# A change to a kernel

A Trainium2 kernel in raw Bass. Each change is traced through the code before it is run; then its result is given, and at the end why.

## The inputs

From the reference program:

~~~python
D_MODEL = 1024
BATCH = 1
SEQ = 256
DEPTH = 2
D_FF = 2816
RWKV_HEADS = 8
RWKV_HEAD_DIM = 64
RWKV_WIDTH = RWKV_HEADS * RWKV_HEAD_DIM
RWKV_DECAY_RANK = 32
RWKV_A_RANK = 32
RWKV_GATE_RANK = 96
MLSTM_HEADS = 4
MLSTM_HEAD_DIM = 128
MLSTM_WIDTH = MLSTM_HEADS * MLSTM_HEAD_DIM
MLSTM_CONV = 4
MLSTM_CHUNK = 128
RWKV_COLS = 3 * RWKV_WIDTH + RWKV_DECAY_RANK + RWKV_A_RANK + RWKV_GATE_RANK
MLSTM_COLS = 4 * MLSTM_WIDTH + 2 * MLSTM_HEADS
GATE_COLS = 2 * D_MODEL
N_IN = RWKV_COLS + MLSTM_COLS + GATE_COLS
RMS_EPS = 1e-6
RWKV_GN_EPS = 64e-5
MLSTM_NORM_EPS = 1e-5
L2_EPS = 1e-12
kernel_name = 'hybrid_rwkv7_mlstm_macaron_adaln'
~~~

The reference program's inputs, by name, type and shape:

~~~text
x: float32 [1, 256, 1024]
c: float32 [1, 1024]
ada_w: float32 [2, 1024, 9216]
ada_b: float32 [2, 9216]
norm_g: float32 [2, 3, 1024]
ffn_w_in: float32 [2, 2, 1024, 5632]
ffn_w_out: float32 [2, 2, 2816, 1024]
mix_w_in: float32 [2, 1024, 5800]
rwkv_mu: float32 [2, 1696]
rwkv_w0: float32 [2, 512]
rwkv_w_up: float32 [2, 32, 512]
rwkv_a0: float32 [2, 512]
rwkv_a_up: float32 [2, 32, 512]
rwkv_g_up: float32 [2, 96, 512]
rwkv_k_k: float32 [2, 512]
rwkv_k_a: float32 [2, 512]
rwkv_r_k: float32 [2, 8, 64]
rwkv_ln_g: float32 [2, 512]
rwkv_ln_b: float32 [2, 512]
mlstm_conv_w: float32 [2, 4, 1024]
mlstm_conv_b: float32 [2, 1024]
mlstm_gate_b: float32 [2, 8]
mlstm_ln_g: float32 [2, 512]
branch_w_rwkv: float32 [2, 512, 1024]
branch_w_mlstm: float32 [2, 512, 1024]
mix_w_out: float32 [2, 1024, 1024]
final_g: float32 [1024]
~~~

## The kernel

This version passes the check below. Parts that the changes do not touch are left out, as marked.

~~~python
from contextlib import ExitStack
import numpy as np
import concourse.bass as bass
from concourse import mybir
F32 = mybir.dt.float32
ALU = mybir.AluOpType
ACT = mybir.ActivationFunctionType
AXX = mybir.AxisListType.X
P = 128
D = 1024
KT = D // P
T = 256
TT = T // P
DEPTH = 2
FF = 2816
NC = FF // P
SLOTS = 4
SLOT = 3 * D
ROUNDS = NC // SLOTS
TAIL = NC - ROUNDS * SLOTS
# ... lines 21 to 43 left out
WIDE = [max(at + w for _, w, at in block) for block in PROJ]
N_PROJ = len(PROJ)
U_GATES = NC + N_PROJ
U_BRANCH = U_GATES + KT
U_OUT = U_BRANCH + 4
N_MIX = N_PROJ + KT + 4 + 4
USES = NC + N_MIX + NC
FILL = [3] * NC + [len(b) for b in PROJ] + [2] * KT + [1] * 4 + [1] * 4 + [3] * NC
HELD_FROM, HELD_TO = NC + 4, U_BRANCH + 2
def ring_slots():
    slots, last, held, had = [], [-SLOTS + s for s in range(SLOTS)], [], []
    for u in range(DEPTH * USES):
        if u % USES == HELD_FROM:
            held.append(min(range(SLOTS), key=lambda s: last[s]))
            had.append(last[held[-1]])
        withheld = held[-1] if HELD_FROM <= u % USES < HELD_TO else None
        slot = min((s for s in range(SLOTS) if s != withheld), key=lambda s: last[s])
        slots.append((slot, last[slot]))
# ... lines 62 to 70 stand in the diff
               ("inverse 1 c", 4), ("uz 1", 2), ("y 1 a", 5), ("y 1 b", 4), ("y 1 c", 2), ("tail", 14))
GATE_BANK = (2, 3, 6, 7, 6, 7, 6, 7)
def gate_steps(place):
    first = 0
    for name, n in GATE_PLACES:
        if name == place:
            return range(first, first + n)
        first += n
# ... lines 79 to 92 left out
SEVEN_BEFORE = {}
for _l in range(DEPTH):
    for _half in range(2):
        for _c in range(NC):
# ... lines 97 to 112 left out
class Steps:
# ... lines 114 to 120 left out
    def step(self, label=None, layer=None):
        self.count += 1
        if label is not None:
            key = (self.layer if layer is None else layer, label)
            assert key not in self.labels, key
            self.labels[key] = self.count
        return self.sem, 1
    def close(self):
        self.numbers[self.name] = self.labels
    def at(self, l, label):
        if self.known is None:
            return self.sem, 1
        return self.sem, self.known[(l, label)]
    def last(self, l=None):
        return self.sem, self.count
def trunk(nc, numbers, x_in, c_in, ada_w, ada_b, norm_g, ffn_w_in, ffn_w_out, mix_w_in, rwkv_mu, rwkv_w0,
          rwkv_w_up, rwkv_a0, rwkv_a_up, rwkv_g_up, rwkv_k_k, rwkv_k_a, rwkv_r_k, rwkv_ln_g, rwkv_ln_b,
          conv_w, conv_b, gate_b, mlstm_ln_g, branch_r, branch_m, w_out, final_g, out):
    with ExitStack() as ctx:
# ... lines 140 to 227 left out
        sig_o = carve(4, T)
# ... lines 229 to 247 left out
        in_sums = view(ada_stage[:, :, :, :].rearrange("p a b c -> p (a b c)"), 2, 4, 4, P)
        in_t_sums = view(arena[:, 3072:5120], 4, 4, P)
        in_parts = view(xn[:, 1, 0:5 * P], 5, P)
# ... lines 251 to 256 left out
        ps = ctx.enter_context(nc.psum_tensor("ps", [P, 8, 512], F32))
        def quad(b):
            return view(ps[:, b, :], 4, P)
        def duo(b):
            return view(ps[:, b, :], 2, T)
        slot_full = [sem(f"slot_full{s}") for s in range(SLOTS)]
        slot_free = sem("slot_free")
# ... lines 264 to 279 left out
        PE = Steps("pe_done", numbers, sem("pe_done"))
        DV = Steps("dve_done", numbers, sem("dve_done"))
        AC = Steps("act_done", numbers, sem("act_done"))
        PO = Steps("pool_done", numbers, sem("pool_done"))
        def slot_of(l, use):
            return RING[l * USES + use][0]
        def t_sums_done(l, name):
            return 4 * (1 + [(None, "start"), (0, "mixer"), (0, "half 1"), (1, "mixer")].index((l, name)))
        def landed(l, use):
            u = l * USES + use
            return slot_full[RING[u][0]], 16 * sum(FILL[n % USES] for n in range(u + 1) if RING[n][0] == RING[u][0])
# ... lines 291 to 296 stand in the diff
            return ada_w[l, n * 512:n * 512 + 512, col:col + BLOCK].rearrange("(k p) n -> p k n", p=P)
        def base(c):
            return 4 + c if c < 2 else 6 - c % 2 * 2
        def units_summed(u):
# ... lines 301 to 305 left out
        def _(sp):
            def chunk(l, half, c):
                use = half * (NC + N_MIX) + c
                slot, col = slot_of(l, use), c * P
                if l or use >= SLOTS:
                    sp.wait_ge(*freed(l, use))
# ... lines 312 to 318 left out
            def ffn(l, half):
                for c in range(NC):
# ... lines 321 to 326 left out
            for l in range(DEPTH):
# ... lines 328 to 330 left out
                for b, pieces in enumerate(PROJ):
                    use = NC + b
                    sp.wait_ge(*freed(l, use))
                    dst = view(ring[:, slot_of(l, use), 0:8 * WIDE[b]], 8, WIDE[b])
                    for col, width, at in pieces:
                        sp.dma_start(dst[:, :, at:at + width], win[:, :, col:col + width])\
                          .then_inc(slot_full[slot_of(l, use)], 16)
                for ct in range(KT):
                    use = U_GATES + ct
                    slot = slot_of(l, use)
                    sp.wait_ge(*freed(l, use))
                    for n, col in enumerate((C_GR, C_GM)):
                        sp.dma_start(view(ring[:, slot, n * 1024:n * 1024 + 1024], 8, P),
                                     win[:, :, col + ct * P:col + ct * P + P]).then_inc(slot_full[slot], 16)
                for n in range(4):
                    use = U_BRANCH + n
                    slot, cols = slot_of(l, use), slice(n % 2 * 512, n % 2 * 512 + 512)
                    sp.wait_ge(*freed(l, use))
                    if use == HELD_TO:
# ... lines 350 to 353 left out
                for n in range(4):
                    use = U_OUT + n
                    slot = slot_of(l, use)
                    sp.wait_ge(*freed(l, use))
# ... lines 358 to 361 left out
            for t in range(TT):
                for n in range(2):
                    sp.wait_ge(*(AC if n else DV).at("end", f"out {t} {n}"))
# ... lines 365 to 368 left out
        def _(po):
# ... lines 370 to 428 left out
            for l in range(DEPTH):
                for half in range(2):
                    for n, (layer, col) in enumerate(ada_blocks(l, half)):
                        for h in range(UNITS):
                            u = (ADA_BEFORE[l, half] + n) * UNITS + h
                            po.wait_ge(ada_done, 4 * units_summed(u - 2))
                            if u == 4 * UNITS:
                                po.wait_ge(*landed(0, 2))
# ... lines 437 to 441 left out
        def _(ac):
            def act(out_, in_, func, label=None, **kw):
                nc.scalar.activation(out_, in_, func, **kw).then_inc(*AC.step(label))
# ... lines 445 to 462 left out
            def ffn(l, half, before):
                nc.scalar.preload_act_table(ACT.Silu)
                for c in range(NC):
                    n = (2 * l + half) * NC + c
                    if half and l + 1 < DEPTH and c == 2:
                        ac.wait_ge(*PE.at(l - 1 if l else None, "params next"))
# ... lines 469 to 479 left out
                    if seven(l, half, c):
                        ac.wait_ge(bank_ready, SEVEN_BEFORE[l, half, c] + 1)
                        nc.scalar.activation(parts[:, 7, :], ps[:, base(c), 0:P], ACT.Copy).then_inc(first_copied, 1)
# ... lines 483 to 490 left out
            def params_of(l, first=0, end=N_PARAM_DMAS):
# ... lines 492 to 517 left out
                for dst, src in params[first:end]:
                    ac.dma_start(dst, src).then_inc(params_full, 16)
            for t in range(TT):
                for n in range(2):
                    ac.wait_ge(*PE.at(None, f"x turned {t} {n}"))
                    act(x[:, 4 * n:4 * n + 4, t * P:t * P + P], quad(2 * t + n), ACT.Copy, f"x {t} {n}")
# ... lines 524 to 529 left out
            for n in range(2):
                ac.wait_ge(*PE.at(None, f"row {n}"))
                act(xn[0:1, n, 0:BLOCK], ps[0:1, n, :], ACT.Copy, f"row {n}")
            ac.wait_ge(*DV.at(None, "factors start"))
            modulated(None, "start")
            for l in range(DEPTH):
# ... lines 536 to 541 left out
                def raw_tiles(first, bank, label):
                    ac.wait_ge(*PE.at(l, label))
                    act(raw[:, first:first + 2, 1:T + 1], duo(bank), ACT.Copy, label)
                def conv_tiles(first, bank, label):
# ... lines 546 to 556 stand in the diff
                            ct = s // 16
                            ac.wait_ge(*PE.at(l, f"gates {ct}"))
                            act(branch_gates[:, ct], duo(GATE_BANK[ct]), ACT.Sigmoid, f"gates {ct}")
                def sigmoids(g):
                    ac.wait_ge(*PE.at(l, f"up w {g}"))
                    ac.wait_ge(*PE.at(l, f"up {g}"))
                    for n, (dst, rows) in enumerate(((sw, RB_W0), (aa, RB_A0))):
                        for q in range(2):
                            p = 2 * g + q
                            act(dst[:, q, :], duo(6 + n)[:, q, :], ACT.Sigmoid, f"sigmoids {g}" if n and q else None,
# ... lines 567 to 587 left out
                act(raw_g[:, 1:T + 1], ps[0:96, 1, 256:512], ACT.Copy, "low rank")
# ... lines 589 to 593 left out
                act(R[:, li, :], ps[0:4, 5, 0:256], ACT.Copy)
                act(R[:, fp, :], ps[0:4, 4, 0:256], ACT.Copy, "i f")
# ... lines 596 to 601 left out
                first_of("k 1")
# ... lines 603 to 608 left out
                act(low_g[:, :], low_g[:, :], ACT.Sigmoid, "low g")
# ... lines 610 to 617 left out
                first_of("q 1")
                decays(1)
                first_of("mk 0")
                first_of("mk 1")
# ... lines 622 to 626 left out
                act(sig_o[:, 0:2, :], duo(0), ACT.Sigmoid, "o 0")
                ac.wait_ge(*PE.at(l, "k turned"))
                for h in range(NH):
                    act(wk[:, h, :], quad(6)[:, h, :], ACT.Copy, "wk" if h == 3 else None,
                        scale=cols_m[:, 16 + h:17 + h])
# ... lines 632 to 639 stand in the diff
                gates("heads")
                for g in range(2):
                    if g:
                        gates("next")
                    gates(f"masks {g} a")
                    for name, dst, bank in (("v", v_tm, 0), ("a", az, 2), ("b", b_tm, 1), ("k", k_tm, 3)):
                        ac.wait_ge(*PE.at(l, f"turned {name} {g}"))
                        if name == "a":
                            act(az[:, :, 0:64], view(ps[:, bank, :], 8, 64), ACT.Copy, f"turned a {g}")
                        else:
                            act(dst[:, :, :, :], view(ps[:, bank, :], 2, 2, P), ACT.Copy, f"turned {name} {g}")
                    gates(f"masks {g} b")
                    def copy(label, dst, bank):
                        for n in range(2):
                            four = slice(4 * n, 4 * n + 4)
                            ac.wait_ge(*PE.at(l, f"{label} {g} {n}"))
                            act(dst[:, four, :], view(ps[:, 3 * n + bank, 0:256], 4, 64), ACT.Copy, f"{label} {g} {n}")
# ... lines 657 to 662 left out
                    act(az[:, :, 64:128], view(ps[:, 1, :], 8, 64), ACT.Copy, f"z0 {g}")
# ... lines 664 to 672 left out
                    for n in range(2):
                        ac.wait_ge(*PE.at(l, f"uz {g} {n}"))
                        act(uz[:, 4 * n:4 * n + 4, :], quad(3 * n), ACT.Copy, f"uz {g} {n}")
                    ac.wait_ge(*PE.at(l, f"h {g}"))
                    h_c = h_s.rearrange("p (q c) n -> p c q n", q=2)
                    act(h_c[:, 0::2], view(ps[:, 4, 0:256], 2, 2, 64), ACT.Copy)
                    act(h_c[:, 1], view(ps[:, 5, 0:128], 2, 64), ACT.Copy, f"h {g}")
# ... lines 680 to 685 left out
                for p in range(3):
# ... lines 687 to 689 left out
                    act(parts[:, 7, :], ps[:, 2 * p, 0:P], ACT.Copy, f"out first {p}")
# ... lines 691 to 700 left out
            AC.layer = "end"
# ... lines 702 to 705 left out
            ac.wait_ge(*PE.at("end", "sum"))
            act(rstd[:, :], ps[:, 0, 0:TT], ACT.Sqrt, "root", scale=1.0 / D, bias=eps[:, 0:1])
            ac.wait_ge(*DV.at("end", "rstd"))
            for t in range(TT):
                ac.wait_ge(*PE.at("end", f"x turned {t} 1"))
# ... lines 711 to 713 left out
        def _(dv):
            V = nc.vector
            def link(l, ins, label=None):
                ins.then_inc(*DV.step(label))
                dv.wait_ge(*DV.last(l))
            def free(ins, label=None):
                ins.then_inc(*DV.step(label))
            def ada_unit(u, sums, stage, full):
# ... lines 722 to 731 left out
            def ada_block(u, sums, place, label):
                dv.wait_ge(ada_done, 4 * (sums + 1))
# ... lines 734 to 787 left out
            def ffn(l, half, before):
                for c in range(NC):
# ... lines 790 to 801 left out
                    if seven(l, half, c):
                        dv.wait_ge(gu_ready, n + 1)
                        both = view(ps[:, base(c):base(c) + 2, :].rearrange("p a b -> p (a b)"), 8, P)
# ... lines 805 to 816 left out
                    if c >= 2:
                        dv.wait_ge(slot_free, l * USES + half * (NC + N_MIX) + c - 1)
# ... lines 819 to 826 left out
                    if c == NC - 2:
                        dv.wait_ge(*PE.at(l, f"ada {half}"))
                        if half == 0:
# ... lines 830 to 832 left out
                            first = 32 if l else 16
# ... lines 834 to 850 left out
            def token_sums(l, name):
                dv.wait_ge(*PO.at(None, "constants"))
                x11, x12, x21, x22 = (hT[:, k:k + 4, t:t + P] for k in (0, 4) for t in (0, P))
                t1, t2, t3, t4 = (t_sums[:, n] for n in range(4))
# ... lines 855 to 858 left out
                V.tensor_tensor(t1, x12, x11, ALU.subtract).then_inc(t_summed, 1)
                V.tensor_tensor(t3, x22, x12, ALU.subtract).then_inc(t_summed, 1)
# ... lines 861 to 863 left out
                V.tensor_tensor(t4, x21, t2, ALU.subtract).then_inc(t_summed, 1)
            def weight_sums(l, half, c):
                if c >= NC or not seven(l, half, c):
                    return
                use, done = half * (NC + N_MIX) + c, 4 * SEVEN_BEFORE[l, half, c]
                w = view(ring[:, slot_of(l, use), 0:2048], 8, 2, P)
                a11, a12, a21, a22 = (w[:, k:k + 4, g, :] for g in range(2) for k in (0, 4))
                s1, s2, s3, s4 = (w_sums[:, c % 2, n] for n in range(4))
                dv.wait_ge(*landed(l, use))
                V.tensor_tensor(s1, a21, a22, ALU.add).then_inc(w_summed, 1)
                V.tensor_tensor(s3, a11, a21, ALU.subtract).then_inc(w_summed, 1)
                dv.wait_ge(w_summed, done + 1)
                V.tensor_tensor(s2, s1, a11, ALU.subtract).then_inc(w_summed, 1)
                dv.wait_ge(w_summed, done + 3)
                V.tensor_tensor(s4, a12, s2, ALU.subtract).then_inc(w_summed, 1)
# ... lines 879 to 883 left out
            def first_factors(l, sums, name):
                free(V.tensor_tensor(shift_c[:, :], sums[:, 0:8], par_a[:, R_ADA:R_ADA + 8], ALU.add))
                free(V.tensor_tensor(scaled[:, :, T], sums[:, 0:8], par_a[:, R_ADA:R_ADA + 8], ALU.add))
                link(l, V.tensor_tensor(scale_c[:, :], sums[:, 8:16], par_a[:, R_ADA + 8:R_ADA + 16], ALU.add))
# ... lines 888 to 905 left out
            def per_head(a, groups, size):
                return view(a, 2, groups // 2).unsqueeze(3).broadcast_to([P, 2, groups // 2, size])
            dv.wait_ge(*AC.at(None, "cond"))
            for u, stage, full in ((0, ada_stage[:, 0], ada_full[0]), (1, ada_stage[:, 1], ada_full[1]),
                                   (4, ada_first[:, 2], first_full[2]), (5, ada_first[:, 3], first_full[3])):
                sums = u if u < 2 else u - 2
                ada_unit(u, sums, stage, (full, 16))
                if u % UNITS:
                    ada_block(u, sums, u // UNITS, f"ada {u // UNITS}")
                if u == 1:
# ... lines 916 to 918 left out
                    for b in range(1, 4):
                        two = slice(2 * b, 2 * b + 2)
                        free(V.tensor_tensor(hT[:, two, :], x[:, two, :],
                                             rs[:, :].unsqueeze(1).broadcast_to([P, 2, T]), ALU.mult),
# ... lines 923 to 934 left out
            params(None, "params next", 7)
# ... lines 936 to 940 left out
            for l in range(DEPTH):
# ... lines 942 to 960 left out
                def in_token_sums():
                    x11, x12, x21, x22 = (hT[:, k:k + 4, t:t + P] for k in (0, 4) for t in (0, P))
                    t1, t2, t3, t4 = (in_t_sums[:, n] for n in range(4))
# ... lines 964 to 966 left out
                    free(V.tensor_tensor(t1, x12, x11, ALU.subtract), "in t1")
                    free(V.tensor_tensor(t3, x22, x12, ALU.subtract))
                    dv.wait_ge(*DV.at(l, "in t1"))
# ... lines 970 to 999 stand in the diff
                    dv.wait_ge(*DV.at(l, f"s1 {label}"))
                    link(l, V.tensor_tensor(s2, s1, a11, ALU.subtract))
                    free(V.tensor_tensor(s4, a12, s2, ALU.subtract), f"sums {label}")
                def conv_pair(label, first):
                    pair(label, lambda i: conv_in[:, first + i, 3:T + 3])
                def shifted(first, label=None):
                    if label is not None:
                        dv.wait_ge(*AC.at(l, label))
                    for i in (first, first + 1):
# ... lines 1009 to 1026 left out
                def prep_first(g):
                    pair = slice(2 * g, 2 * g + 2)
# ... lines 1029 to 1049 left out
                    free(V.tensor_scalar(kk[:, :, :], duo(4), L2_EPS * L2_EPS, None, ALU.max), f"kk floor {g}")
                def prep_last(g):
                    ar, bt, kt, hats = sets[g]
                    pair = slice(2 * g, 2 * g + 2)
                    r_, k_, v_ = (raw[:, 4 * n + 2 * g:4 * n + 2 * g + 2, 1:T + 1] for n in range(3))
                    dv.wait_ge(*PE.at(l, f"bonus {g}"))
                    free(V.tensor_tensor(y_r[:, pair, :], duo(5), v_, ALU.mult), f"bonus {g}")
# ... lines 1057 to 1067 left out
                    chunk_end = pend[:, g, :].unsqueeze(2).broadcast_to([P, 8, 64])
# ... lines 1069 to 1074 left out
                def convolved(first, label=None):
                    if label is not None:
                        dv.wait_ge(*AC.at(l, label))
                    for i in (first, first + 1):
# ... lines 1079 to 1091 left out
                pair_sums("k 1")
# ... lines 1093 to 1099 left out
                pair("k 1", lambda i: raw[:, 6 + i, 1:T + 1])
# ... lines 1101 to 1106 left out
                pair_sums("q 1")
                pair_sums("mk 0")
# ... lines 1109 to 1111 left out
                pair_sums("mk 1")
                conv_pair("mk 0", 4)
                prep_last(1)
                conv_pair("mk 1", 6)
# ... lines 1116 to 1119 left out
                for c in range(2):
                    for h in range(NH):
                        free(V.scalar_tensor_tensor(
                            e_t[:, 4 * c + h, :], duo(6 + h // 2)[:, h % 2, c * P:c * P + P],
                            cols_m[:, 4 * c + h:4 * c + h + 1], neg_mask[:, :], ALU.add, ALU.min),
                            "e args" if c == 1 and h == 3 else None)
                convolved(6)
                free(V.memset(v_aug[:, :, :, 128:129], 1.0))
# ... lines 1128 to 1133 stand in the diff
                    dv.wait_ge(*PE.at(l, f"scores {c}"))
                    free(V.scalar_tensor_tensor(e_t[:, 4 * c:4 * c + 4, :], quad(4 + c), scale,
                                                e_t[:, 4 * c:4 * c + 4, :], ALU.mult, ALU.mult), f"weights {c}")
# ... lines 1137 to 1142 stand in the diff
                link(l, V.tensor_copy(den, num[:, :, 128:129].rearrange("p a b -> p (a b)")))
                link(l, V.scalar_tensor_tensor(size, den, -1.0, den, ALU.mult, ALU.max))
                link(l, V.tensor_tensor(size, size, cols_m[:, 8:16], ALU.max))
                link(l, V.reciprocal(stat[:, 2, 0:8], stat[:, 2, 0:8]))
                ym4 = yn_m.rearrange("p a (b c) -> p a b c", b=4)
                for c in range(2):
                    free(V.tensor_tensor(ym4[:, c], num[:, 4 * c:4 * c + 4, 0:128],
                                         stat[:, 2, 4 * c:4 * c + 4].unsqueeze(2).broadcast_to([P, 4, P]),
                                         ALU.mult), "num read" if c else None)
# ... lines 1152 to 1154 left out
                for h in range(NH):
# ... lines 1156 to 1158 left out
                    free(V.scalar_tensor_tensor(y_m[:, h, :], duo(4 + h // 2)[:, h % 2, :],
                                                par_b[:, RB_MLG + h:RB_MLG + h + 1], sig_o[:, h, :],
                                                ALU.mult, ALU.mult), "y_m" if h == 3 else None)
                dv.wait_ge(*DV.last(l))
                for g in range(2):
# ... lines 1164 to 1168 left out
                    for q in range(2):
                        dv.wait_ge(*PE.at(l, f"m_t {g} {q}"))
                        for h in range(2):
                            free(V.tensor_tensor(m_t[:, 4 * q + h:4 * q + h + 3:2], view(ps[:, 2 * h + q, :], 2, 4, 64),
                                                 mask_t[:, :, :].unsqueeze(1).broadcast_to([P, 2, 4, 64]), ALU.mult),
                                 f"m_t {g} {2 * h + q}")
                    dv.wait_ge(*PE.at(l, f"m_n {g}"))
                    for m in range(3):
                        free(V.tensor_tensor(m_n[:, m].rearrange("p (e h) n -> p h e n", h=2),
                                             ps[:, 4:6, 0:256].rearrange("p h (e n) -> p h e n", n=64),
                                             mask_n[:, m, :].unsqueeze(1).unsqueeze(1).broadcast_to([P, 2, 4, 64]),
                                             ALU.mult), f"m_n {g} {m}")
                        if m == 0:
                            dv.wait_ge(*DV.at(l, f"m_t {g} 3"))
                            free(V.tensor_tensor(xt[:, :, :], m_t[:, :, 0, :],
                                                 ident2[:, :].unsqueeze(1).broadcast_to([P, 8, 64]), ALU.add),
# ... lines 1185 to 1216 left out
                    free(V.tensor_tensor(view(diag.rearrange("p a b -> p (a b)"), 2, 2, 64),
                                         ident2[:, :].unsqueeze(1).unsqueeze(1).broadcast_to([P, 2, 2, 64]),
                                         view(pend[:, g, :], 2, 4)[:, :, 1:3].unsqueeze(3).broadcast_to([P, 2, 2, 64]),
# ... lines 1220 to 1230 left out
                    h3, s2 = h_s.rearrange("p (q c) n -> p q c n", q=2), s_s.rearrange("p (q c) n -> p q c n", q=2)
# ... lines 1232 to 1251 left out
                t1, t2, t3, t4 = (merged_sums[:, n] for n in range(4))
                def out_weight_sums(p):
                    use = U_OUT + p
                    w = view(ring[:, slot_of(l, use), 0:2048], 8, 2, P)
                    a11, a12, a21, a22 = (w[:, k:k + 4, g, :] for g in range(2) for k in (0, 4))
                    s1, s2, s3, s4 = (out_sums[:, p, n] for n in range(4))
                    dv.wait_ge(*landed(l, use))
                    free(V.tensor_tensor(s1, a21, a22, ALU.add), f"out s1 {p}")
                    free(V.tensor_tensor(s3, a11, a21, ALU.subtract), f"out s3 {p}")
                    dv.wait_ge(*DV.at(l, f"out s1 {p}"))
# ... lines 1262 to 1284 left out
                for p in range(3):
                    both = view(ps[:, 2 * p:2 * p + 2, :].rearrange("p a b -> p (a b)"), 8, P)
                    dv.wait_ge(*PE.at(l, f"out {p}"))
                    dv.wait_ge(*AC.at(l, f"out first {p}"))
# ... lines 1289 to 1309 left out
            for b in range(4):
                residual_part(DEPTH - 1, "half 1", b)
                for n in ((), (), (1,), (2, 3))[b]:
                    dv.wait_ge(*AC.at("end", f"squares {n}"))
# ... lines 1314 to 1317 left out
            dv.wait_ge(*AC.at("end", "root"))
            link("end", V.reciprocal(rstd[:, :], rstd[:, :]), "rstd")
            for t in range(TT):
                dv.wait_ge(*PE.at("end", f"x turned {t} 0"))
# ... lines 1322 to 1325 left out
        def _(pe):
# ... lines 1327 to 1364 left out
            def ffn(l, half, name, before):
                use0 = half * (NC + N_MIX)
                n0 = (2 * l + half) * NC
                def up(c):
                    w = view(ring[:, slot_of(l, use0 + c), 0:2048], 8, 2, P)
                    pe.wait_ge(*landed(l, use0 + c))
# ... lines 1371 to 1385 left out
                def up_of_seven(c, w):
                    x11, x12, x21, x22 = (lambda j, k=k, t=t: hT[:, k + j, t:t + P] for k in (0, 4) for t in (0, P))
                    a11, a12, a21, a22 = (lambda j, k=k, g=g: w[:, k + j, g, :] for g in range(2) for k in (0, 4))
                    t1, t2, t3, t4 = (lambda j, n=n: t_sums[:, n, j, :] for n in range(4))
                    s1, s2, s3, s4 = (lambda j, n=n: w_sums[:, c % 2, n, j, :] for n in range(4))
                    summed = 4 * SEVEN_BEFORE[l, half, c]
                    both = view(ps[:, base(c):base(c) + 2, :].rearrange("p a b -> p (a b)"), 8, P)
# ... lines 1393 to 1401 left out
                    product(2, s3, t3).then_inc(bank_ready, 1)
# ... lines 1403 to 1408 left out
                    product(6, s4, x22).then_inc(gu_ready, 1)
                def last_sums():
                    pe.wait_ge(hid_ready, n0 + NC - 1)
# ... lines 1412 to 1414 left out
                    if half and l + 1 < DEPTH:
                        pe.wait_ge(params_full, 16 * N_PARAM_DMAS * (l + 2))
                        params("params next", 6)
# ... lines 1418 to 1420 left out
                def down(c):
                    w = view(ring[:, slot_of(l, use0 + c), 2048:3072], 8, P)
                    pe.wait_ge(hid_ready, n0 + c + 1)
                    for k in range(KT):
                        last = mm(duo(k // 2)[:, k % 2, :], w[:, k, :], hid[:, c % 2, :],
                                  start=(c == 0 and k % 2 == 0), stop=(c == NC - 1), skip_group_check=True)
                        if c == NC - 1 and k % 2:
                            last.then_inc(*PE.step(f"Y {name} {k // 2}"))
                    if c < NC - 1:
# ... lines 1430 to 1433 left out
                for c in range(1, NC):
                    if c + 1 < NC:
# ... lines 1436 to 1465 left out
            params("params next", 7)
# ... lines 1467 to 1475 left out
            for l in range(DEPTH):
# ... lines 1477 to 1480 left out
                def block_of(b):
                    use = NC + b
                    pe.wait_ge(*landed(l, use))
                    return view(ring[:, slot_of(l, use), 0:8 * WIDE[b]], 8, WIDE[b])
                def product(out_, w, cols, tokens=None, after=False):
                    for k in range(KT):
                        if after:
                            hT_ready(l, "half 0", k)
                        if tokens is None:
# ... lines 1490 to 1493 left out
                            last.then_inc(slot_free, 1)
                            owed[0] = False
                    return last
                def tile(bank, n, w, at, rows=P, label=None):
# ... lines 1498 to 1509 stand in the diff
                    def one(place, w, x_):
                        for j in range(4):
                            last = mm(both[:, place, :], w(j), x_(j), start=(j == 0), stop=(j == 3))
                            if j == 0 and owed[0]:
                                last.then_inc(slot_free, 1)
                                owed[0] = False
# ... lines 1516 to 1530 stand in the diff
                def gates(place):
                    for s in gate_steps(place):
                        ct, half, k = s // 16, s // 8 % 2, s % 8
                        use = U_GATES + ct
                        if s % 16 == 0:
                            pe.wait_ge(*landed(l, use))
                            pe.wait_ge(*(AC.at(l, f"gates {ct - 2}") if ct >= 4 else
                                         DV.at(l, (f"mv {ct}", "num read")[ct // 2])))
                        w = view(ring[:, slot_of(l, use), half * 1024:half * 1024 + 1024], 8, P)
                        last = mm(duo(GATE_BANK[ct])[:, half, :], w[:, k, :], hT[:, k, :], start=(k == 0),
                                  stop=(k == KT - 1))
                        if owed[0]:
                            last.then_inc(slot_free, 1)
                            owed[0] = False
                        if s % 16 == 15:
                            last.then_inc(*PE.step(f"gates {ct}"))
                            owed[0] = True
                def r_up(g):
                    for q in range(2):
                        p = 2 * g + q
                        for n, rows in enumerate((slice(0, 32), slice(32, 64))):
                            last = mm(duo(6 + n)[:, q, :], up_wa[rows, p * P:p * P + P], low_wa[rows, :])
# ... lines 1553 to 1564 left out
                def head_rows(h):
                    return ident[0:4, h:h + 1].broadcast_to([4, P])
# ... lines 1567 to 1580 left out
                pair("k 1")
# ... lines 1582 to 1610 left out
                pair("q 1")
# ... lines 1612 to 1616 left out
                pair("mk 0")
# ... lines 1618 to 1620 left out
                pair("mk 1")
                owed[0] = True
                w = block_of(7)
                pe.wait_ge(*DV.at(l, "mk 0"))
                def values(half, at, *tiles):
                    for t in tiles:
                        last = product(ps[:, 2 + t, half * 256:half * 256 + 256], w, slice(at, at + 256),
                                       slice(t * P, t * P + P))
                        if half:
                            last.then_inc(*PE.step(f"mv {t}"))
# ... lines 1631 to 1634 left out
                for h in range(NH):
                    last = mm(duo(6 + h // 2)[:, h % 2, :], head_rows(h), R[:, nm, :])
# ... lines 1637 to 1644 left out
                pe.wait_ge(*DV.at(l, "mk 1"))
# ... lines 1646 to 1656 left out
                for h in range(NH):
                    last = turn(quad(6)[:, h, :], qk[:, 4 + h, 0:P])
                last.then_inc(*PE.step("k turned"))
# ... lines 1660 to 1678 stand in the diff
                    dst = ps[:, 4 + i // 2, (i % 2) * 256:(i % 2) * 256 + 129]
                    last = mm(dst, e_t[:, i, :], v_aug[:, c, h, :], stop=(c == 0))
                    if c:
                        last = mm(dst, q_in[:, h, :], c_aug[:, h, :], start=False)
                last.then_inc(*PE.step("num"))
                gates("num")
                chunks = [slice(64 * c, 64 * c + 64) for c in range(2)]
                def turned_heads():
                    pe.wait_ge(*DV.at(l, "m normed"))
                    for h in range(NH):
                        for c in range(2):
                            last = turn(duo(4 + h // 2)[:, h % 2, c * P:c * P + P], yn_m[:, c, h * P:h * P + P])
                        if h % 2:
                            last.then_inc(*PE.step(f"y_m {h // 2}"))
                for g in range(2):
# ... lines 1694 to 1696 left out
                    def tokens(t, c=None):
                        return slice(t * P, t * P + P) if c is None else slice(t * P + 64 * c, t * P + 64 * c + 64)
# ... lines 1699 to 1704 left out
                    if g:
                        gates("next")
# ... lines 1707 to 1745 left out
                    for n in range(2):
                        first = [DV.at(l, f"m_n {g} 0"), AC.at(l, f"turned {'ak'[n]} {g}")]
                        batch("p2", n, 0, nt, n16, first + ([DV.at(l, f"m_n {g} 2")] if n else []))
# ... lines 1749 to 1845 left out
                def branch(n, j, y, label):
                    use = U_BRANCH + 2 * n + j // 2
                    if j % 2 == 0:
                        pe.wait_ge(*landed(l, use))
# ... lines 1850 to 1872 left out
                def out_pair(p):
                    w = view(ring[:, slot_of(l, U_OUT + p), 0:2048], 8, 2, P)
                    both = view(ps[:, 2 * p:2 * p + 2, :].rearrange("p a b -> p (a b)"), 8, P)
# ... lines 1876 to 1886 left out
                t1, t2, t3, t4 = (merged_sums[:, n] for n in range(4))
                pe.wait_ge(*DV.at(l, "merge 1"))
                for p in range(3):
                    both, a11, a12, a22, s1, s2, s3, s4 = out_pair(p)
                    pe.wait_ge(*landed(l, U_OUT + p))
                    seventh(both[:, 0, :], a11, m11)
                pe.wait_ge(*DV.at(l, "out t1"))
                for p in range(2):
                    both, a11, a12, a22, s1, s2, s3, s4 = out_pair(p)
                    pe.wait_ge(*DV.at(l, f"out s1 {p}"))
                    seventh(both[:, 5, :], s1, t1)
                pe.wait_ge(*DV.at(l, "merge 3"))
                for p in range(3):
                    both, a11, a12, a22, s1, s2, s3, s4 = out_pair(p)
                    seventh(both[:, 1, :], a12, m21)
                    pe.wait_ge(*DV.at(l, "out t3"))
                    pe.wait_ge(*DV.at(l, f"out s3 {p}"))
                    seventh(both[:, 2, :], s3, t3)
                    pe.wait_ge(*DV.at(l, "out t4"))
                    seventh(both[:, 3, :], a22, t4, f"out bank {p}")
                    if p == 2:
                        pe.wait_ge(*DV.at(l, "out s1 2"))
                        seventh(both[:, 5, :], s1, t1)
                    pe.wait_ge(*DV.at(l, "out t2"))
                    pe.wait_ge(*DV.at(l, f"out s2 {p}"))
                    seventh(both[:, 4, :], s2, t2)
                    pe.wait_ge(*DV.at(l, f"out s4 {p}"))
# ... lines 1914 to 1916 left out
                pe.wait_ge(*landed(l, U_OUT + 3))
# ... lines 1918 to 1930 left out
            for b in range(4):
                pe.wait_ge(*DV.at(DEPTH - 1, f"x half 1 {b}"))
                if b == 3:
                    pe.wait_ge(*DV.at(DEPTH - 1, "end squares"))
# ... lines 1935 to 1954 left out
    for _ in range(2):
# ... lines 1956 to 1962 left out
~~~

## The check

Each version is built for the chip and then run in the instruction-level simulator with its race detector on. The run must end, and the outputs must be finite and agree with the reference within bounds. A version can fail by a data race, a semaphore race, a deadlock, NaN or inf, wrong values, a read of memory that it has not written, or a refusal by the build. The simulator fills memory that was never written with NaN and refuses most reads of bytes that still belong to an earlier tile. The race detector takes semaphore waits and drains, with what follows from them, as order. Queue order serves between TensorE's matmuls and transposes, except in the row-tile case below; on another engine it does not order a compute instruction's write after an earlier compute instruction's read, whatever the distance. It also counts as data races, when nothing orders them, two engines on one PSUM bank and 32-partition quadrant, reads included; two matmuls from different row tiles of one tiling mode into one bank and quadrant; and two Pool instructions in which different Q7 cores both read or both write the same 16 partitions, the cores being counted from each operand's start partition. A wait on an engine's compute instruction covers its earlier compute instructions. Most reads of SBUF or PSUM bytes last written under another tensor's name are refused, padding included.

## Change 1, to the kernel above

~~~diff
--- before.py
+++ after.py
@@ -62,9 +62,16 @@
         last[slot] = u
     return slots, held, had
 RING, HELD, HELD_BEFORE = ring_slots()
-PAIRS = (("k 1", 2, (2, 0), (2, 128)), ("q 1", 0, (5, 128), (5, 256)), ("mk 0", 2, (6, 0), (6, 128)),
-         ("mk 1", 0, (6, 256), (7, 0)))
+PAIRS = (("k 1", 2, 0, (2, 0), (2, 128)), ("q 1", 0, 1, (5, 128), (5, 256)), ("mk 0", 2, 0, (6, 0), (6, 128)),
+         ("mk 1", 0, 1, (6, 256), (7, 0)),
+         ("o 1", 2, 1, (9, 128), (9, 256)))
 PAIR_NAMES = [pair[0] for pair in PAIRS]
+def pair_before(label, buffers):
+    i, at = PAIR_NAMES.index(label), 2 if buffers else 1
+    return next((PAIR_NAMES[n] for n in reversed(range(i)) if PAIRS[n][at] == PAIRS[i][at]), None)
+def pair_uses(label):
+    _, _, _, top, bottom = PAIRS[PAIR_NAMES.index(label)]
+    return [U_GATES + top] if bottom is None else [NC + b for b in sorted({top[0], bottom[0]})]
 GATE_PLACES = (("num", 36), ("heads", 4), ("masks 0 a", 8), ("masks 0 b", 4), ("inverse 0 p", 2), ("inverse 0 a", 2), ("inverse 0 b", 2),
                ("inverse 0 c", 2), ("uz 0", 2), ("y 0 a", 5), ("y 0 b", 4), ("y 0 c", 2), ("next", 3),
                ("masks 1 a", 8), ("masks 1 b", 4), ("inverse 1 p", 2), ("inverse 1 a", 5), ("inverse 1 b", 2),
@@ -291,6 +298,11 @@
         def tile_weights(l, place):
             b, at = place
             return view(ring[:, slot_of(l, NC + b), 0:8 * WIDE[b]], 8, WIDE[b])[:, :, at:at + P]
+        def pair_weights(l, label):
+            _, _, _, top, bottom = PAIRS[PAIR_NAMES.index(label)]
+            return tile_weights(l, top), tile_weights(l, bottom)
+        def parts_of(label):
+            return in_parts, in_parts[:, 3 + PAIR_NAMES.index(label) % 2, :]
         def freed(l, use):
             return slot_free, RING[l * USES + use][1] + 1
         def ada_rows(l, col, n):
@@ -546,11 +558,11 @@
                     ac.wait_ge(*PE.at(l, label))
                     act(conv_in[:, first:first + 2, 3:T + 3], duo(bank), ACT.Copy, label)
                 def first_of(label):
-                    i = PAIR_NAMES.index(label)
+                    bank = PAIRS[PAIR_NAMES.index(label)][1]
                     ac.wait_ge(*PE.at(l, f"{label} bank"))
-                    if i >= 2:
-                        ac.wait_ge(*DV.at(l, PAIR_NAMES[i - 2]))
-                    act(in_parts[:, 3 + i % 2, :], ps[:, PAIRS[i][1], 0:P], ACT.Copy, f"{label} first")
+                    if pair_before(label, False) is not None:
+                        ac.wait_ge(*DV.at(l, pair_before(label, False)))
+                    act(parts_of(label)[1], ps[:, bank, 0:P], ACT.Copy, f"{label} first")
                 def gates(place):
                     for s in gate_steps(place):
                         if s % 16 == 15:
@@ -632,8 +644,9 @@
                 for b in range(2):
                     ac.wait_ge(*PE.at(l, f"state {b}"))
                     act(c_aug[:, 2 * b:2 * b + 2, :], duo(4 + b)[:, :, 0:129], ACT.Copy, f"state {b}")
-                ac.wait_ge(*PE.at(l, "o 1"))
-                act(sig_o[:, 2:4, :], duo(1), ACT.Sigmoid, "o 1")
+                first_of("o 1")
+                ac.wait_ge(*DV.at(l, "o 1"))
+                act(sig_o[:, 2:4, :], sig_o[:, 2:4, :], ACT.Sigmoid, "o 1")
                 ac.wait_ge(*DV.at(l, "m variance"))
                 act(stat[:, 1, 0:8], stat[:, 1, 0:8], ACT.Sqrt, "m deviation", scale=1.0 / P, bias=eps[:, 2:3])
                 gates("num")
@@ -970,30 +983,29 @@
                     link(l, V.tensor_tensor(t2, x22, t1, ALU.subtract))
                     free(V.tensor_tensor(t4, x21, t2, ALU.subtract), "in t sums")
                 def pair(label, dst):
-                    i = PAIR_NAMES.index(label)
-                    bank, first = PAIRS[i][1], in_parts[:, 3 + i % 2, :]
+                    bank = PAIRS[PAIR_NAMES.index(label)][1]
+                    sums, first = parts_of(label)
                     both = view(ps[:, bank:bank + 2, :].rearrange("p a b -> p (a b)"), 8, P)
                     a, b = dst(0), dst(1)
                     dv.wait_ge(*PE.at(l, label))
                     dv.wait_ge(*AC.at(l, f"{label} first"))
                     dv.wait_ge(*DV.last(l))
-                    link(l, V.tensor_tensor(in_parts[:, 0, :], first, both[:, 4, :], ALU.add))
+                    link(l, V.tensor_tensor(sums[:, 0, :], first, both[:, 4, :], ALU.add))
                     free(V.tensor_tensor(a[:, 0:P], first, both[:, 1, :], ALU.add))
-                    link(l, V.tensor_tensor(in_parts[:, 1:3, :], in_parts[:, 0:1, :].broadcast_to([P, 2, P]),
+                    link(l, V.tensor_tensor(sums[:, 1:3, :], sums[:, 0:1, :].broadcast_to([P, 2, P]),
                                             both[:, 2:6:3, :], ALU.add))
-                    free(V.tensor_tensor(b[:, 0:P], in_parts[:, 1, :], both[:, 3, :], ALU.add))
-                    free(V.tensor_tensor(b[:, P:T], in_parts[:, 1, :], both[:, 5, :], ALU.add))
-                    link(l, V.tensor_tensor(a[:, P:T], in_parts[:, 2, :], both[:, 6, :], ALU.add), label)
+                    free(V.tensor_tensor(b[:, 0:P], sums[:, 1, :], both[:, 3, :], ALU.add))
+                    free(V.tensor_tensor(b[:, P:T], sums[:, 1, :], both[:, 5, :], ALU.add))
+                    link(l, V.tensor_tensor(a[:, P:T], sums[:, 2, :], both[:, 6, :], ALU.add), label)
                 def pair_sums(label):
-                    i = PAIR_NAMES.index(label)
-                    _, _, top, bottom = PAIRS[i]
-                    if i >= 2:
-                        dv.wait_ge(*PE.at(l, PAIR_NAMES[i - 2]))
-                    for b in sorted({top[0], bottom[0]}):
-                        dv.wait_ge(*landed(l, NC + b))
-                    a, b = tile_weights(l, top), tile_weights(l, bottom)
+                    buffer = PAIRS[PAIR_NAMES.index(label)][2]
+                    if pair_before(label, True) is not None:
+                        dv.wait_ge(*PE.at(l, pair_before(label, True)))
+                    for use in pair_uses(label):
+                        dv.wait_ge(*landed(l, use))
+                    a, b = pair_weights(l, label)
                     a11, a12, a21, a22 = a[:, 0:4, :], a[:, 4:8, :], b[:, 0:4, :], b[:, 4:8, :]
-                    s1, s2, s3, s4 = (in_sums[:, i % 2, n] for n in range(4))
+                    s1, s2, s3, s4 = (in_sums[:, buffer, n] for n in range(4))
                     dv.wait_ge(*DV.last(l))
                     free(V.tensor_tensor(s1, a21, a22, ALU.add), f"s1 {label}")
                     free(V.tensor_tensor(s3, a11, a21, ALU.subtract))
@@ -1128,6 +1140,7 @@
                 for t in range(TT):
                     dv.wait_ge(*PE.at(l, f"mv {t}"))
                     free(V.tensor_copy(v_aug[:, t, :, 0:128], quad(2 + t)), f"mv {t}")
+                pair_sums("o 1")
                 dv.wait_ge(*AC.at(l, "e"))
                 scale = float(P) ** -0.5
                 for c in range(2):
@@ -1137,6 +1150,7 @@
                 dv.wait_ge(*PE.at(l, "inter spread"))
                 free(V.scalar_tensor_tensor(q_in[:, :, :], quad(7), scale, qk[:, 0:4, P:T], ALU.mult, ALU.mult),
                      "q_in")
+                pair("o 1", lambda i: sig_o[:, 2 + i, :])
                 dv.wait_ge(*PE.at(l, "num"))
                 num = ps[:, 4:8, :].rearrange("p a (b c) -> p (a b) c", b=2)
                 den, size = stat[:, 3, 0:8], stat[:, 2, 0:8]
@@ -1498,12 +1512,11 @@
                     last = product(ps[0:rows, bank, n * 256:n * 256 + 256], w, slice(at, at + rows))
                     if label is not None:
                         last.then_inc(*PE.step(label))
-                def pair(label):
-                    i = PAIR_NAMES.index(label)
-                    _, bank, top, bottom = PAIRS[i]
-                    for b in sorted({top[0], bottom[0]}):
-                        pe.wait_ge(*landed(l, NC + b))
-                    a, b = tile_weights(l, top), tile_weights(l, bottom)
+                def pair(label, begin=True, end=True):
+                    _, bank, buffer, _, _ = PAIRS[PAIR_NAMES.index(label)]
+                    for use in pair_uses(label):
+                        pe.wait_ge(*landed(l, use))
+                    a, b = pair_weights(l, label)
                     both = view(ps[:, bank:bank + 2, :].rearrange("p a b -> p (a b)"), 8, P)
                     def halves(w, k):
                         return lambda j: w[:, k + j, :]
@@ -1516,15 +1529,18 @@
                         return last
                     x11, x12, x21, x22 = (lambda j, k=k, t=t: hT[:, k + j, t:t + P] for k in (0, 4) for t in (0, P))
                     t1, t2, t3, t4 = (lambda j, n=n: in_t_sums[:, n, j, :] for n in range(4))
-                    s1, s2, s3, s4 = (lambda j, n=n: in_sums[:, i % 2, n, j, :] for n in range(4))
-                    if i >= 2:
-                        pe.wait_ge(*DV.at(l, PAIR_NAMES[i - 2]))
-                    one(0, halves(a, 0), x11)
-                    one(1, halves(a, 4), x21)
-                    pe.wait_ge(*DV.at(l, "in t sums"))
-                    one(3, halves(b, 4), t4)
-                    pe.wait_ge(*DV.at(l, f"sums {label}"))
-                    one(2, s3, t3).then_inc(*PE.step(f"{label} bank"))
+                    s1, s2, s3, s4 = (lambda j, n=n: in_sums[:, buffer, n, j, :] for n in range(4))
+                    if begin:
+                        if pair_before(label, False) is not None:
+                            pe.wait_ge(*DV.at(l, pair_before(label, False)))
+                        one(0, halves(a, 0), x11)
+                        one(1, halves(a, 4), x21)
+                        pe.wait_ge(*DV.at(l, "in t sums"))
+                        one(3, halves(b, 4), t4)
+                        pe.wait_ge(*DV.at(l, f"sums {label}"))
+                        one(2, s3, t3).then_inc(*PE.step(f"{label} bank"))
+                    if not end:
+                        return
                     one(4, s2, t2)
                     one(5, s1, t1)
                     one(6, s4, x22).then_inc(*PE.step(label))
@@ -1660,19 +1676,18 @@
                 for h in range(NH):
                     last = mm(quad(7)[:, h, :], head_rows(h), R[:, wi, P:T])
                 last.then_inc(*PE.step("inter spread"))
-                tile(1, 0, w, 128)
+                pe.wait_ge(*DV.at(l, "mv 1"))
+                pair("o 1", end=False)
                 pe.wait_ge(*AC.at(l, "wk"))
-                pe.wait_ge(*DV.at(l, "mv 0"))
                 for h in range(NH):
                     if h % 2 == 0:
                         pe.wait_ge(*DV.at(l, f"weights {h // 2}"))
                     last = mm(duo(4 + h // 2)[:, h % 2, 0:129], wk[:, h, :], v_aug[:, 0, h, :])
                     if h % 2:
                         last.then_inc(*PE.step(f"state {h // 2}"))
-                tile(1, 1, w, 256, label="o 1")
+                pair("o 1", begin=False)
                 owed[0] = True
                 pe.wait_ge(*DV.at(l, "q_in"))
-                pe.wait_ge(*DV.at(l, "mv 1"))
                 pe.wait_ge(*AC.at(l, "state 1"))
                 for i in range(8):
                     c, h = divmod(i, NH)
~~~

### Trace

1. The hunks in the diff's order.
   - PAIRS gains a buffer field and a fifth entry, `("o 1", 2, 1, (9, 128), (9, 256))`: PSUM banks 2 and 3, `in_sums` buffer 1, ring block 9. `pair_before` and `pair_uses` are new.
   - `pair_weights` and `parts_of` are new; `parts_of` names `in_parts` and its row 3 or 4.
   - ACT `first_of` uses the helpers.
   - ACT replaces the direct read of bank 1 with `first_of("o 1")`, a wait on DV "o 1" and an in-place sigmoid on `sig_o[:, 2:4]`.
   - DVE `pair` and `pair_sums` use the helpers.
   - DVE adds `pair_sums("o 1")` after the `mv` copies.
   - DVE adds `pair("o 1", ...)` after `q_in`.
   - PE `pair` takes `begin` and `end`.
   - PE drops the two bank 1 tiles and the waits on "mv 0" and "mv 1" at their old places. It adds a wait on "mv 1" and the two halves of the pair.

2. Helper values. Does each old pair keep its old predecessor? For "mk 0", bank 2 and buffer 0 both give "k 1". For "mk 1", bank 0 and buffer 1 give "q 1". "k 1" and "q 1" give None. These equal the old `PAIR_NAMES[i - 2]`. For "o 1" (i = 4), bank 2 gives "mk 0" and buffer 1 gives "mk 1". `pair_uses("o 1")` is `[NC + 9]`, because the set `{9, 9}` has one member.

3. `in_sums` buffer 1. Its last reader is the PE pair "mk 1". `dv.wait_ge(*PE.at(l, pair_before(label, True)))` waits for that before s1 to s4 are rewritten. PE waits on `sums o 1` before s3, and s1, s2 and s4 follow in queue order. Within the shown pair code this closes.

4. `in_parts` row 3. It is 3 + 4 % 2 = 3, last used by "mk 0". `first_of` waits on DV "mk 0" before writing it. Rows 0 to 2 are written by DVE after `dv.wait_ge(*DV.last(l))`, and the `link` calls order the steps inside. The storage behind `xn`, `ada_stage` and `arena[:, 3072:5120]` has other users whose lines are left out. Whether one of them overwrites these bytes before "o 1" cannot be settled here.

5. Ring slot. DVE reads block 9 in `pair_sums`, and PE reads it in `one`. The next `slot_free` increment is on a matmul after `owed[0] = True`, which follows the "o 1" matmuls. PE has by then waited on `sums o 1`, so DVE's reads are covered. If an increment for block 8 or 9 is still owed when the pair begins, it is given at j == 0 of the first `one`, once. The count is unchanged.

6. Deadlock check. PE issues "inter spread", then waits on "mv 1" and `sums o 1`. DVE reaches these after the `mv` copies and a wait on the long-finished PE "mk 1". DVE then does weights, waits on "inter spread" (issued before the new PE waits), does q_in, and waits on PE "o 1" and ACT "o 1 first". ACT reaches `first_of` after the "state 1" copy, which needs PE's state matmuls. Those need weights and `wk`, and neither needs DV "o 1". PE's second half, places 4 to 6, waits on nothing further. No cycle appears.

7. PSUM use inside the pair. `both` has eight places of 128 fp32 values: places 0 to 3 are bank 2 and places 4 to 6 are bank 3. These banks held the `mv` values. PE waits on DV "mv 1" first, and a wait on a later DVE step also covers "mv 0". ACT reads place 0 (bank 2) after "o 1 bank", while PE's second half writes only bank 3. DVE reads after PE "o 1" and after ACT's copy. Inside the pair the banks are kept apart.

8. Removed waits. "mv 0" guarded `v_aug[:, 0]` for the state matmuls, and "mv 1" guarded `v_aug[:, 1]` for num. The new wait on "mv 1" stands ahead of both, so `v_aug` closes.

9. Who next writes banks 2 and 3, and what does that writer wait for? After the pair, PE runs:
   `pe.wait_ge(*DV.at(l, "q_in"))`, `pe.wait_ge(*AC.at(l, "state 1"))`, the eight num groups in banks 4 to 7, then `gates("num")`.
   This place covers 36 steps, s = 0 to 35. At s = 0, ct = 0 and `GATE_BANK[0]` = 2. The waits are `landed(l, U_GATES)` and, with ct < 4, `DV.at(l, (f"mv {ct}", "num read")[ct // 2])`, which is "mv 0". At s = 16, ct = 1, the bank is 3 and the wait is "mv 1". Only at s = 32 (ct = 2, bank 6) does it wait on "num read". The body of `gates` is unchanged.

10. Is either reader of bank 2 covered by those waits? On DVE, `pair("o 1", ...)` is issued after q_in, so its steps carry higher numbers than "q_in", "mv 0" and "mv 1". A wait on q_in does not cover it. On ACT, `first_of("o 1")` follows the "state 1" copy, so the wait on "state 1" does not cover the read of `ps[:, 2, 0:P]`. PE has no wait on DV "o 1" or on ACT "o 1 first" before s = 0.

11. Could `landed(l, U_GATES)` carry the order indirectly? That DMA waits on `slot_free` through `freed`, and in the mixer the printed increments come from PE matmuls. None of them waits on DVE's "o 1". The num loop's printed lines hold only matmuls. The path stays open.

12. The overlap by hand. PE's matmul at s = 0 writes `duo(2)[:, 0, :]`, columns 0 to 255 of bank 2. ACT reads columns 0 to 127, and DVE reads places 1, 2 and 3, columns 128 to 511. At s = 8 PE writes columns 256 to 511, and at s = 16 it writes bank 3, where places 4 to 6 are read. These are the same bytes, and the same bank and quadrants. The Trainium skill's PSUM page says the hardware does not arbitrate two engines on one bank and quadrant: it is an error, and a colliding read can return wrong data. Semaphores must therefore guard the bank, and here none does.

13. In-place sigmoid. ACT waits on DV "o 1", whose `link` is the last of the pair, and the free writes into `sig_o` precede it. The read is ordered and the operands are fp32 SBUF. The VectorE sums each take at most one PSUM input, as the skill requires.

14. Weighing. The hidden aliases of step 4 are only possible faults. The missing order between the "o 1" readers of banks 2 and 3 and the first gate matmuls follows from the printed lines and exists in every layer. Even if the values happen to survive by timing, the detector has no semaphore path to order them. The forecast is a data race on PSUM bank 2, first between ACT's or DVE's "o 1" reads and PE's gate 0 matmul.

Verdict before the run: it fails with a data race (chance of passing: 4 in 100).

### Result

The version failed with a data race.

~~~text
PsumBankConflict: PSUM bank conflict (core 0): PE WRITE(ps) and the earlier Activation READ(ps) both use PSUM bank 2, partitions 0-31, and nothing orders them: the earlier instruction is Activation instruction #152 and engine PE is only synchronized with Activation instructions through #151.
Prior Instruction I-1161 : ACT Activation wait:S[dve_done]>=257 out=[dt.float32@xn_set+1408:[[2048, 128], [1, 128]]] in=[dt.float32@ps_set+1024:[[4096, 128], [1, 128]], 0, 1, 0] func=ActivationFunctionType.Copy  update:S[act_done]++1
Current Instruction I-7489 :  PE Matmult wait:S[dve_done]>=308 out=[dt.float32@ps_set+1024:[[4096, 128], [1, 256]]] in=[dt.float32@hT_set:[[2048, 128], [1, 256]], dt.float32@ring_set+9216:[[12288, 128], [1, 128]]] start_tensor_calc=True stop_tensor_calc=False tile_size=(128, 128) tile_position=(0, 0)  update:S[slot_free]++1
~~~

## Trying a fix

Steps 9 to 12 found this: I-1161 is ACT's `first_of("o 1")` copy of bank 2, ACT instruction #152, and I-7489 is the first gate matmul, ordered only through #151. Gates 0 and 1 must wait for DV "o 1", which covers both readers of banks 2 and 3.

~~~diff
--- before.py
+++ after.py
@@ -1552,5 +1552,5 @@
                             pe.wait_ge(*landed(l, use))
                             pe.wait_ge(*(AC.at(l, f"gates {ct - 2}") if ct >= 4 else
-                                         DV.at(l, (f"mv {ct}", "num read")[ct // 2])))
+                                         DV.at(l, ("o 1", "num read")[ct // 2])))
                         w = view(ring[:, slot_of(l, use), half * 1024:half * 1024 + 1024], 8, P)
                         last = mm(duo(GATE_BANK[ct])[:, half, :], w[:, k, :], hT[:, k, :], start=(k == 0),
~~~

DVE's "o 1" follows its own bank reads and its wait on ACT's "o 1 first", so one wait orders both engines before gates 0 and 1. PE has issued the whole pair and "num" by then, and DVE's pair needs neither gate, so no cycle arises. No count changes. The remaining risk is an unprinted reuse of `in_parts`, `in_sums`, `in_t_sums` or `sig_o` that the first race hid; a pass is still more likely. Chance of passing: 77 in 100.

The patched version passed the check.

The pass bears out that waiting on DV "o 1" closes the race; the feared unprinted reuse did not show, and the patched version was not run on a chip. The patch cures the fault. Gate 0 waits for more than its own bank needs: it writes bank 2 alone, yet also waits for DVE's last reads of bank 3. Gate 1 needs those reads to be done, and gate 0's wait, earlier in PE's queue, already covers them. No run tested either gate's wait alone.

## Why change 1 failed

The deciding rule comes from the check and the Trainium skill's PSUM page: two engines on one bank and quadrant need an order, reads included. The hardware does not arbitrate, and colliding readers can get wrong data, so a chip is exposed when the accesses overlap, and also when a gate matmul writes first, since it writes columns still to be read. Before the change "o 1" used bank 1, so the `mv` copies were, in the printed lines, the last readers that the old gate waits had to cover.

The trace in hindsight. Steps 9 and 10 decided it, and the message confirms the ACT side of step 10 to the instruction. The trace also named DVE's reads of both banks; the message does not show them, but the same repair orders them. Step 6 says that PE's second half "waits on nothing further"; with `begin=False` it still runs `pe.wait_ge(*landed(l, use))`, which the first half has already met, so the conclusion holds. Step 4 left the storage behind `xn`, `ada_stage` and `arena` to left-out lines; the patched version shows no fault there in the simulator. Step 13's fp32 for `sig_o` rests on the left-out definition of `carve`. Step 5's place for the owed increment rests on left-out lines too: whether `owed[0]` is still true when the pair begins is not printed. The deadlock check in step 6 is likewise borne out for the simulator by that pass.

To carry over. When a result is moved to other PSUM banks, find the next user of each new bank, on any engine, and check that what it has waited for covers the new accesses of every other engine to the same quadrants, since a wait kept from the old readers may name too early a step.
